# Recurrent mixer and top-4 mixture of 32 experts for 256 tokens

A Trainium2 kernel in raw Bass, and a series of changes to it. Each change is traced through the code, then its result is given.

The kernel mixes 256 tokens with 256 context tokens through a scan-based layer and then routes every token to 4 of 32 experts. In the expert part an item is one expert with up to 64 token slots, and each item streams 12 weight chunks through a ring of four slots that the Sync engine loads. The Scalar engine copies a chunk into whi as float32r, the Vector engine or, for chunks 2, 6 and 10, the Pool engine writes the remainder into wlo, and the Tensor engine multiplies the stationary tokens by both, two chunks to a sum, with the sums alternating between psum[4] and psum[5]. The Scalar engine empties those banks into zS and yS, fold uses psum[6], gather and spread use psum[7], and scatter accumulates in psum[0] to psum[3]. Counting semaphores such as hi_done, lo_dve, w_used, z_ready and y_ready, whose targets grow by a fixed number per item, order the engines.

## The inputs

The reference program's inputs, by name, type and shape:

~~~text
x: float32 [1, 256, 1024]
c: float32 [1, 1024]
ctx: float32 [1, 256, 1024]
c_ctx: float32 [1024]
w_mod: float32 [1, 1024, 6144]
b_mod: float32 [1, 6144]
norm_pre_mix: float32 [1, 1024]
norm_post_mix: float32 [1, 1024]
norm_pre_ffn: float32 [1, 1024]
norm_post_ffn: float32 [1, 1024]
w_in: float32 [1, 1024, 5120]
conv_w: float32 [1, 4, 1024]
conv_b: float32 [1, 1024]
lru_wa: float32 [1, 2, 4, 256, 256]
lru_ba: float32 [1, 2, 1024]
lru_wx: float32 [1, 2, 4, 256, 256]
lru_bx: float32 [1, 2, 1024]
lru_lambda: float32 [1, 2, 1024]
pool_w: float32 [1, 4, 256, 256]
pool_scale: float32 [1, 1024]
w_rnn_proj: float32 [1, 1024, 1024]
w_pool_proj: float32 [1, 1024, 1024]
w_out: float32 [1, 1024, 1024]
router_w: float32 [1, 1024, 32]
router_b: float32 [1, 32]
exp_w1: float32 [1, 32, 1024, 2048]
exp_b1: float32 [1, 32, 2048]
exp_w2: float32 [1, 32, 1024, 1024]
exp_b2: float32 [1, 32, 1024]
~~~

## The kernel

This version passes the check below. Parts that the changes do not touch are left out, as marked.

~~~python
from contextlib import ExitStack
import numpy as np
import concourse.bass as bass
from concourse import mybir
F32 = mybir.dt.float32
F32R = mybir.dt.float32r
I32 = mybir.dt.int32
U32 = mybir.dt.uint32
ALU = mybir.AluOpType
ACT = mybir.ActivationFunctionType
AX = mybir.AxisListType
ds = bass.ds
P = 128
D = 1024
KT = D // P
SEQ = 256
CTX = 256
TOK = CTX + SEQ
TT = SEQ // P
HEADS = 4
ROW = 64
ROWS = SEQ // ROW
PAD = 8
PROW = ROW + 2 * PAD
CONV = 4
E = 32
TOPK = 4
SLOTS = 64
MORE = 16
ITEMS = E + MORE
EPS = 1e-6
LIMIT = 7.0
ALPHA = 1.702
CHUNK = 256
CW = KT * CHUNK
RING = 4
BANK = 512
CPI = 12
HALF = 512
AHEAD = 5
SPLITS = 6
BLOCK_COL = [0, D, HALF, D + HALF]
POOL_LO = (2, 6, 10)
DVE_LO = tuple(c for c in range(CPI) if c not in POOL_LO)
ARENA = SPLITS * 2 * CW
# ... lines 46 to 48 left out
COL = {}
# ... lines 50 to 54 left out
NVEC = P + 64
# ... lines 56 to 72 left out
def build(nc, I, out):
    ctx = ExitStack()
    with ctx:
        def sb(name, shape, dt=F32):
            return ctx.enter_context(nc.sbuf_tensor(name, shape, dt))
        def sem(name):
            return ctx.enter_context(nc.semaphore(name))
# ... lines 80 to 89 left out
        psum = [ctx.enter_context(nc.psum_tensor(f"bank{b}", [P, BANK], F32)) for b in range(8)]
# ... lines 91 to 132 left out
        def colsum(q):
            o = 2 * CW + q * CHUNK if q < 8 else 10240 + (q - 8) * CHUNK
            return arena[:, o:o + CHUNK]
        o = 6144
        GP = 2 * ROWS * PROW
# ... lines 138 to 140 left out
        CP = CTX + CONV - 1
        o = 10240
        xrp = arena[:, o:o + KT * 2 * CP].rearrange("p (j s t) -> p j s t", j=KT, s=2)
        def tmp(n):
            a = 16384 + n * 1024
            return arena[:, a:a + 1024].rearrange("p (j t) -> p j t", j=2)
        thr, thi, tnh, dec, rt, amul, bb, hs = (tmp(n) for n in range(8))
        nrow = arena[:, 21504:24576].rearrange("p (r d) -> p r d", r=3)
        def alias(name, n, at):
            return nc.alloc_sbuf_tensor_at(name, [P, n], F32R, offset=at)
# ... lines 151 to 154 left out
        RB = bufB
# ... lines 156 to 178 left out
        xhl = alias("xhl", 1024, bufB_at + 4 * 2048)[:, :].rearrange("p (k q c) -> p k q c", k=KT, q=2)
        ahl = alias("ahl", 1024, bufB_at + 4 * 3072)[:, :].rearrange("p (k q c) -> p k q c", k=KT, q=2)
        zS = [gbuf[:, 1024 + q * 512:1536 + q * 512] for q in range(2)]
        yS = m2[:, 0:1024]
# ... lines 183 to 224 left out
        JOBS = len(read_at)
        def bank_of(kind, n):
            return psum[4 + number[kind, n] % 4]
        def cols(w, c):
            return w[:, c * CHUNK:(c + 1) * CHUNK].rearrange("(k p) n -> p k n", p=P)
        w_in, w_mod = I["w_in"][0], I["w_mod"][0]
        ROW_GROUP = [2, 4, 3, 5]
# ... lines 232 to 255 left out
        def chunk_of(kind, n):
            r = chunk_no[kind, n] % RING
            return ring[:, r * CW:(r + 1) * CW]
        def chunk_used(n):
            kind, m = next(key for key, c in chunk_no.items() if c == n)
            if kind == "lru":
                return gates_done, m + 1
            if kind in ("xr", "pw"):
                m += {"xr": 1, "pw": 3}[kind]
            return job_done, number[kind, m] + 1
        NF = len(chunks)
        def raw(c):
            r = (NF + c) % RING
            return ring[:, r * CW:(r + 1) * CW], ring_landed[r], per[r]
        def raw_wait(eng, i, c):
            _, landed_sem, base = raw(c)
            eng.wait_ge(landed_sem, i * (16 * CPI // RING) + (base + 16 * (c // RING + 1)))
        def lo_wait(eng, i, c):
            if c in POOL_LO:
                eng.wait_ge(lo_pool, i * len(POOL_LO) + (POOL_LO.index(c) + 1))
            else:
                eng.wait_ge(lo_dve, i * len(DVE_LO) + (DVE_LO.index(c) + 1))
        def expert_src(e, c):
            b, q = c // 2, c % 2
            w, col = (I["exp_w1"], BLOCK_COL[b]) if b < 4 else (I["exp_w2"], (b - 4) * HALF)
            return w[0, ds(e, 1), q * 512:(q + 1) * 512, col:col + HALF].rearrange("a (k p) n -> p (a k) n", p=P)
        def xrows(src):
            return src.broadcast_to([P, src.shape[-1]])
        block = ctx.enter_context(nc.Block())
        @block.sync
        def _(sp):
            def load_raw(e, c):
                dst, landed_sem, _ = raw(c)
                sp.dma_start(dst.rearrange("p (k n) -> p k n", k=4), expert_src(e, c)).then_inc(landed_sem, 16)
            for n, parts in enumerate(chunks):
                if n >= RING:
                    sp.wait_ge(*chunk_used(n - RING))
                for src, o in parts:
                    r = (n % RING) * CW + o
                    w = int(np.prod(src.shape)) // P
                    dst = ring[:, r:r + w]
                    if len(src.shape) == 4:
                        dst = dst.rearrange("p (g k n) -> p g k n", g=src.shape[1], k=src.shape[2])
                    else:
                        dst = dst.rearrange("p (k n) -> p k n", k=src.shape[1])
                    sp.dma_start(dst, src).then_inc(ring_landed[n % RING], 16)
# ... lines 302 to 310 left out
            for c in range(CPI):
                if c < RING:
                    sp.wait_ge(*chunk_used(NF + c - RING))
                else:
                    lo_wait(sp, 0, c - RING)
                load_raw(0, c)
            sp.wait_ge(items_ready, 1)
            last_item = sp.value_load(more[0:1, 0:1], min_val=0, max_val=MORE - 1) + (E - 1)
            with sp.Fori(1, last_item + 1) as i:
                e = sp.value_load(tabE[0:1, ds(i, 1)], min_val=0, max_val=E - 1)
                for c in range(CPI):
                    lo_wait(sp, i if c >= RING else i - 1, (c - RING) % CPI)
                    load_raw(e, c)
            for t in range(TT):
# ... lines 325 to 328 left out
        def _(pool):
            g = nc.gpsimd
            chain = [0]
            def link(ins):
                chain[0] += 1
                ins.then_inc(pool_chain, 1)
                pool.wait_ge(pool_chain, chain[0])
# ... lines 336 to 344 left out
            pool.wait_ge(consts_ready, 1)
            g.tensor_tensor(folder[:, :], ident[:, 0:SLOTS], ident[:, SLOTS:P], ALU.add)
            g.memset(xrp[:, :, :, 0:2], 0.0)
            g.memset(xrp[:, :, :, CP - 1:CP], 0.0)
# ... lines 349 to 359 left out
            def gmod_load(q):
                c = ROW_GROUP[q // 4] * 4 + q % 4
                pool.dma_start(gchunk[q % 2], cols(w_mod, c)).then_inc(gmod_landed[q % 2], 16)
            def gmod_sum(q):
                w = gchunk[q % 2]
                pool.wait_ge(gmod_landed[q % 2], 16 * (q // 2 + 1))
                sb_ = sT[:, :].rearrange("p (k s) -> p k s", s=2)[:, :, 0:1].broadcast_to([P, KT, CHUNK])
                link(g.tensor_tensor(w, w, sb_, ALU.mult))
                link(g.tensor_tensor(w[:, 0:4], w[:, 0:4], w[:, 4:8], ALU.add))
                link(g.tensor_tensor(w[:, 0:2], w[:, 0:2], w[:, 2:4], ALU.add))
                g.tensor_tensor(colsum(q), w[:, 0], w[:, 1], ALU.add).then_inc(sums_ready, 1)
                pool.wait_ge(sums_ready, q + 1)
                if q + 2 < 16:
                    gmod_load(q + 2)
# ... lines 374 to 403 left out
            def make_lo(i, c):
                raw_ap, _, _ = raw(c)
                pool.wait_ge(hi_done, i * CPI + (c + 1))
                g.tensor_tensor(wlo[c % SPLITS].rearrange("p k n -> p (k n)"), raw_ap,
                                whi[c % SPLITS].rearrange("p k n -> p (k n)").bitcast(F32),
                                ALU.subtract).then_inc(lo_pool, 1)
# ... lines 410 to 417 left out
        def _(pe):
            mm = nc.tensor.matmul
            job = [0]
            def start_job():
                m = job[0]
                if m >= 4:
                    reader, count = read_at[m - 4]
                    pe.wait_ge(read_act if reader == "A" else read_dve, count)
                return psum[4 + m % 4]
            def end_job(ins):
                job[0] += 1
                ins.then_inc(job_done, 1)
            def arrive(kind, n):
                c = chunk_no[kind, n]
                pe.wait_ge(ring_landed[c % RING], landed[c])
                return chunk_of(kind, n)
            pe.wait_ge(consts_ready, 1)
            pe.wait_ge(vecs_landed, 16 * 13)
            for kind, n, _ in plan:
# ... lines 437 to 466 left out
                elif kind == "mod":
                    w = arrive("mod", n).rearrange("p (k n) -> p k n", k=KT)
                    for k in range(KT):
                        last = mm(b[0:2, 0:CHUNK], sT[:, 2 * k:2 * k + 2], w[:, k, :], start=(k == 0), stop=(k == KT - 1))
                    end_job(last)
                elif kind == "mt":
# ... lines 473 to 480 left out
                elif kind == "xr":
                    w = arrive("xr", n - n % 2).rearrange("p (k n) -> p k n", k=KT)
                    j = n % 2
                    for k in range(KT):
                        last = mm(b[:, :], w[:, k, j * P:(j + 1) * P], uT[:, k, :], start=(k == 0), stop=(k == KT - 1))
                    end_job(last)
                elif kind in ("xp", "gg", "mr", "mp", "rp", "pp"):
# ... lines 488 to 493 left out
                    for j in range(2):
                        for k in range(KT):
                            last = mm(b[:, j * SEQ:(j + 1) * SEQ], w[:, k, j * P:(j + 1) * P], src[:, k, :],
                                      start=(k == 0), stop=(k == KT - 1))
                    end_job(last)
                elif kind == "pw":
# ... lines 500 to 503 left out
                    for j in range(2):
                        for k in range(2):
                            last = mm(b[:, j * SEQ:(j + 1) * SEQ], w[:, n, k, j * P:(j + 1) * P],
                                      xpp[:, n, k * ROWS:(k + 1) * ROWS, PAD:PAD + ROW], start=(k == 0), stop=(k == 1))
                    end_job(last)
                elif kind == "rs":
                    pe.wait_ge(sums_ready, 2 * n + 2)
                    for q in range(2):
                        last = mm(b[:, q * CHUNK:(q + 1) * CHUNK], ones[:, :], colsum(2 * n + q), start=True, stop=True)
                    end_job(last)
                elif kind == "wo":
# ... lines 515 to 517 left out
                    for t in range(TT):
                        for k in range(KT):
                            last = mm(b[:, t * CHUNK:(t + 1) * CHUNK], mgT[:, k, t * P:(t + 1) * P], w[:, k, :],
                                      start=(k == 0), stop=(k == KT - 1))
                    end_job(last)
                elif kind == "vt":
                    if n == 0:
                        pe.wait_ge(v_ready, TT)
                    for kk in range(2):
                        for t in range(TT):
                            k = 2 * n + kk
                            last = nc.tensor.transpose(b[:, kk * SEQ + t * P:kk * SEQ + (t + 1) * P],
                                                       vtok[:, t, k * P:(k + 1) * P], ident[:, :])
                    end_job(last)
                elif kind == "lg":
                    pe.wait_ge(read_act, read_at[number["vt", 2]][1])
                    pe.wait_ge(read_dve, read_at[number["vt", 3]][1])
                    for t in range(TT):
                        for k in range(KT):
                            last = mm(b[:, t * E:(t + 1) * E], vT[:, k, t * P:(t + 1) * P], rw[:, k * E:(k + 1) * E],
                                      start=(k == 0), stop=(k == KT - 1))
                    end_job(last)
                elif kind == "rk":
                    pe.wait_ge(mask_ready, 1)
                    mm(b[:, 0:E], upper[:, :], mask[:, 0, :], start=True, stop=True)
                    mm(b[:, E:2 * E], upper[:, :], mask[:, 1, :], start=True, stop=False)
                    mm(b[:, E:2 * E], ones[:, :], mask[:, 0, :], start=False, stop=True)
                    mm(b[:, 2 * E:3 * E], ones[:, :], mask[:, 0, :], start=True, stop=False)
                    end_job(mm(b[:, 2 * E:3 * E], ones[:, :], mask[:, 1, :], start=False, stop=True))
                elif kind == "ct":
                    pe.wait_ge(comb_ready, 1)
                    for t in range(TT):
                        last = nc.tensor.transpose(b[0:E, t * P:(t + 1) * P], comb_v[:, t, :], ident[:, :])
                    end_job(last)
            for reader, count in read_at[JOBS - 4:]:
                pe.wait_ge(read_act if reader == "A" else read_dve, count)
            pe.wait_ge(gates_read, 2 * HEADS)
            pe.wait_ge(late_landed, 16 * 4)
            def gather():
                for k in range(KT):
                    for t in range(TT):
                        last = mm(psum[7][:, k * SLOTS:(k + 1) * SLOTS], vtok[:, t, k * P:(k + 1) * P], sel[:, t, :],
                                  start=(t == 0), stop=(t == TT - 1))
                last.then_inc(gather_done, 1)
            def chunk(i, c, stat):
                if c < CPI:
                    b, q = c // 2, c % 2
                    pe.wait_ge(hi_done, i * CPI + (c + 1))
                    lo_wait(pe, i, c)
                    for k in range(4):
                        lhs = stat[:, 4 * q + k].rearrange("p q c -> p (q c)")
                        for w in (whi, wlo):
                            last = mm(psum[4 + b % 2][:, :], lhs, w[c % SPLITS][:, k, :],
                                      start=(q == 0 and k == 0 and w is whi), stop=(q == 1 and k == 3 and w is wlo))
                    last.then_inc(w_used, 1)
            def fold(i, b):
                pe.wait_ge(z_ready, i * 4 + (b + 1))
                o = (b % 2) * 256
                for f in range(4):
                    last = mm(psum[6][:, o + f * SLOTS:o + (f + 1) * SLOTS], zS[b % 2][:, f * P:(f + 1) * P],
                              folder[:, :], start=True, stop=True)
                last.then_inc(fold_done, 1)
            def spread():
                for t in range(TT):
                    last = nc.tensor.transpose(psum[7][:, t * P:(t + 1) * P], selw[:, t, :], ident[:, :])
                last.then_inc(gt_done, 1)
            def scatter():
                for t in range(TT):
                    for half in range(2):
                        last = mm(psum[2 * t + half][:, :], gt[:, t * P:(t + 1) * P], yS[:, half * 512:(half + 1) * 512],
                                  start=False, stop=False, skip_group_check=True)
                last.then_inc(scatter_done, 1)
            def item(i, first=False, last=False):
                pe.wait_ge(xhi_ready, i + 1)
                pe.wait_ge(xlo_ready, i + 1)
                if not first:
                    pe.wait_ge(y_ready, i * 2 - 1)
                chunk(i, 0, xhl)
                chunk(i, 1, xhl)
                if not first:
                    pe.wait_ge(y_ready, i * 2)
                chunk(i, 2, xhl)
                chunk(i, 3, xhl)
                fold(i, 0)
                if not first:
                    scatter()
                pe.wait_ge(selw_ready, i + 1)
                spread()
                chunk(i, 4, xhl)
                chunk(i, 5, xhl)
                pe.wait_ge(glu_ready, i * 2 + 1)
                fold(i, 1)
                chunk(i, 6, xhl)
                chunk(i, 7, xhl)
                pe.wait_ge(act_ready, i * 2 + 1)
                fold(i, 2)
                pe.wait_ge(ahi_ready, i * 2 + 1)
                pe.wait_ge(alo_ready, i * 2 + 1)
                chunk(i, 8, ahl)
                pe.wait_ge(glu_ready, i * 2 + 2)
                fold(i, 3)
                if not last:
                    pe.wait_ge(sel_ready, i + 2)
                    pe.wait_ge(gt_ready, i + 1)
                    gather()
                pe.wait_ge(ahi_ready, i * 2 + 2)
                pe.wait_ge(alo_ready, i * 2 + 2)
                chunk(i, 9, ahl)
                chunk(i, 10, ahl)
                chunk(i, 11, ahl)
            pe.wait_ge(sel_ready, 1)
            gather()
            pe.wait_ge(read_dve, read_at[number["ct", 0]][1])
            for t in range(TT):
                for half in range(2):
                    last = mm(psum[2 * t + half][:, :], combT[:, t * P:(t + 1) * P], b2s[:, half * 512:(half + 1) * 512],
                              start=True, stop=False, skip_group_check=True)
            last.then_inc(acc_init, 1)
            item(0, first=True)
            pe.wait_ge(items_ready, 1)
            last_item = pe.value_load(more[0:1, 0:1], min_val=0, max_val=MORE - 1) + (E - 1)
            with pe.Fori(1, last_item) as i:
                item(i)
            item(last_item, last=True)
            pe.wait_ge(y_ready, last_item * 2 + 2)
            pe.wait_ge(gt_ready, last_item + 1)
            scatter()
        @block.scalar
        def _(act):
# ... lines 647 to 661 left out
            def link(ins):
                chain[0] += 1
                ins.then_inc(act_chain, 1)
                act.wait_ge(act_chain, chain[0])
            def job_of(kind, n):
                act.wait_ge(job_done, number[kind, n] + 1)
                return bank_of(kind, n)
            act.wait_ge(read_dve, 1)
            a.activation(small[:, 0:16], vecT[:, 0:16], ACT.Tanh, scale=0.5).then_inc(silu_th, 1)
# ... lines 671 to 693 left out
            for s in range(2 * HEADS):
# ... lines 695 to 698 left out
                for j in range(2):
                    c = d * KT + 2 * h + j
                    a.activation(thr[:, j, :], psum[j][:, :], ACT.Tanh, bias=lamw[:, 64 + c:65 + c], scale=0.5)
                    ins = a.activation(thi[:, j, :], psum[2 + j][:, :], ACT.Tanh, bias=lamw[:, 80 + c:81 + c], scale=0.5)
                ins.then_inc(gates_read, 1)
                act.wait_ge(gates_read, s + 1)
# ... lines 705 to 712 left out
                if s < 4:
                    b = job_of("xp", s)
                    ins = a.activation(xpp[:, s, :, PAD:PAD + ROW], b[:, :].rearrange("p (r q) -> p r q", q=ROW), ACT.Copy)
                    ins.then_inc(read_act, 1)
                else:
                    b = job_of("gg", s - 4)
                    a.activation(gbuf[:, (s - 4) * 512:(s - 3) * 512], b[:, :], ACT.Copy).then_inc(read_act, 1)
# ... lines 720 to 725 left out
            for gi in range(4):
# ... lines 727 to 731 left out
                ins.then_inc(read_act, 1)
            def make_hi(i, c, used=True):
                raw_ap, _, _ = raw(c)
                raw_wait(act, i, c)
                if used:
                    act.wait_ge(w_used, i * CPI + (c + 1 - SPLITS))
                a.activation(whi[c % SPLITS].rearrange("p k n -> p (k n)"), raw_ap, ACT.Copy).then_inc(hi_done, 1)
            act.wait_ge(job_done, number["rp", 3] + 1)
            for c in range(4):
# ... lines 741 to 743 left out
                ins.then_inc(read_act, 1)
                act.wait_ge(read_act, read_at[number["wo", c]][1])
                for t in range(TT):
                    a.activation(bufB[:, t * CHUNK:(t + 1) * CHUNK], mlat[:, t, c * CHUNK:(c + 1) * CHUNK], ACT.Square,
                                 accum_out=small[:, 64 + 4 * t + c:65 + 4 * t + c]).then_inc(ssq2_ready, 1)
                act.wait_ge(ssq2_ready, 2 * c + 2)
                if c == 2:
                    make_hi(0, 0, used=False)
            act.wait_ge(var2, 1)
            a.activation(stat[:, 16:18], stat[:, 14:16], ACT.Sqrt).then_inc(root2, 1)
            make_hi(0, 1, used=False)
            for t in range(TT):
                act.wait_ge(x1_ready, t + 1)
                a.activation(bufB[:, t * D:(t + 1) * D], x1[:, t, :], ACT.Square,
                             accum_out=stat[:, 20 + t:21 + t]).then_inc(ssq3_ready, 1)
            act.dma_start(b2s, I["exp_b2"][0]).then_inc(late_landed, 16)
            act.wait_ge(var3, 1)
            a.activation(stat[:, 24:26], stat[:, 22:24], ACT.Sqrt).then_inc(root3, 1)
            make_hi(0, 2, used=False)
            make_hi(0, 3, used=False)
            for n in (0, 2):
                b = job_of("vt", n)
                ins = a.activation(m2[:, n * 512:(n + 1) * 512], b[:, :], ACT.Copy)
                ins.then_inc(read_act, 1)
            make_hi(0, 4, used=False)
            act.wait_ge(neg_max, 1)
            for t in range(TT):
                a.activation(ew[:, t, :], mx[:, t, 0:TOPK], ACT.Exp, bias=stat[:, 28 + t:29 + t],
                             accum_out=stat[:, 30 + t:31 + t]).then_inc(exps_ready, 1)
            def take_tokens(n):
                act.wait_ge(gather_done, n)
                a.activation(xhl[:, :, 0, :], psum[7][:, :].rearrange("p (k c) -> p k c", k=KT),
                             ACT.Copy).then_inc(xhi_ready, 1)
            def take_block(i, c):
                b = c // 2
                act.wait_ge(w_used, i * CPI + (c + 1))
                dst = zS[b % 2] if b < 4 else yS[:, (b - 4) * 512:(b - 3) * 512]
                a.activation(dst, psum[4 + b % 2][:, :], ACT.Copy).then_inc(z_ready if b < 4 else y_ready, 1)
            def sigmoid(i, p):
                act.wait_ge(glu_ready, i * 2 + (p + 1))
                a.activation(sg, glu, ACT.Sigmoid, scale=ALPHA).then_inc(sig_ready, 1)
            def act_hi(i, p):
                act.wait_ge(act_ready, i * 2 + (p + 1))
                a.activation(ahl[:, 4 * p:4 * p + 4, 0, :], actf.rearrange("p (f c) -> p f c", f=4),
                             ACT.Copy).then_inc(ahi_ready, 1)
            def item(i, last=False):
                def ahead(c):
                    n = c + AHEAD
                    if n < CPI:
                        make_hi(i, n)
                    elif not last:
                        make_hi(i + 1, n - CPI)
                ahead(0)
                ahead(1)
                take_block(i, 1)
                ahead(2)
                ahead(3)
                take_block(i, 3)
                sigmoid(i, 0)
                act.wait_ge(gt_done, i + 1)
                a.activation(gt, psum[7][:, 0:SEQ], ACT.Copy).then_inc(gt_ready, 1)
                ahead(4)
                ahead(5)
                take_block(i, 5)
                act_hi(i, 0)
                ahead(6)
                ahead(7)
                take_block(i, 7)
                sigmoid(i, 1)
                ahead(8)
                act_hi(i, 1)
                if not last:
                    take_tokens(i + 2)
                ahead(9)
                take_block(i, 9)
                ahead(10)
                ahead(11)
                take_block(i, 11)
            take_tokens(1)
            item(0)
            act.wait_ge(items_ready, 1)
            last_item = act.value_load(more[0:1, 0:1], min_val=0, max_val=MORE - 1) + (E - 1)
            with act.Fori(1, last_item) as i:
                item(i)
            item(last_item, last=True)
            act.wait_ge(scatter_done, last_item + 1)
            for t in range(TT):
                for half in range(2):
                    a.activation(gbuf[:, 0:512], psum[2 * t + half][:, :], ACT.Square,
                                 accum_out=small[:, 32 + 2 * t + half:33 + 2 * t + half]).then_inc(ssq4_ready, 1)
                    act.wait_ge(ssq4_ready, 2 * t + half + 1)
            act.wait_ge(var4, 1)
            a.activation(small[:, 40:42], small[:, 38:40], ACT.Sqrt).then_inc(root4, 1)
        @block.vector
        def _(dve):
            v = nc.vector
            chain = [0]
            def link(ins):
                chain[0] += 1
                ins.then_inc(dve_chain, 1)
                dve.wait_ge(dve_chain, chain[0])
            def job_of(kind, n):
                dve.wait_ge(job_done, number[kind, n] + 1)
                return bank_of(kind, n)
            def col(name, n=0, w=1):
                return vecT[:, COL[name] + n:COL[name] + n + w]
            dve.wait_ge(consts_ready, 2)
            pos = slotno[:, 0:ROW]
            for gi, w in enumerate((2, 4, 8, 16)):
                q = icnt[:, gi * ROW:(gi + 1) * ROW]
                t = m2[:, 0:ROW]
                link(v.tensor_scalar(t, pos, -1.0, float(ROW), ALU.mult, ALU.add))
                link(v.tensor_scalar(t, t, w / 2.0, None, ALU.min))
                link(v.tensor_scalar(q, pos, w / 2.0, None, ALU.min))
                link(v.tensor_tensor(q, q, t, ALU.add))
            v.reciprocal(icnt[:, :], icnt[:, :]).then_inc(consts_ready, 1)
# ... lines 860 to 863 left out
            L = lambda n: lamw[:, 16 * n:16 * n + 16]
# ... lines 865 to 928 left out
            for s in range(2 * HEADS):
# ... lines 930 to 943 left out
                for j in range(2):
                    ca, cb = amul[:, j, CTX:TOK], bb[:, j, CTX:TOK]
                    if d:
                        ca, cb = ca[:, ::-1], cb[:, ::-1]
                    o = hs[:, j, CTX:TOK] if d else hT[:, 2 * h + j, :]
                    ins = v.tensor_tensor_scan(o, ca, cb, hs[:, j, CTX - 1:CTX], ALU.mult, ALU.add)
                if d:
# ... lines 951 to 981 left out
            def make_lo(i, c):
                if c in DVE_LO:
                    raw_ap, _, _ = raw(c)
                    dve.wait_ge(hi_done, i * CPI + (c + 1))
                    v.tensor_tensor(wlo[c % SPLITS].rearrange("p k n -> p (k n)"), raw_ap,
                                    whi[c % SPLITS].rearrange("p k n -> p (k n)").bitcast(F32),
                                    ALU.subtract).then_inc(lo_dve, 1)
# ... lines 989 to 993 left out
            dve.wait_ge(xres_landed, 16)
            for t in range(TT):
                link(v.scalar_tensor_tensor(mlat[:, t, :], mlat[:, t, :], stat[:, 18 + t:19 + t], rows[:, 0, :],
                                            ALU.mult, ALU.mult))
                v.tensor_tensor(x1[:, t, :], x1[:, t, :], mlat[:, t, :], ALU.add).then_inc(x1_ready, 1)
            make_lo(0, 0)
            dve.wait_ge(ssq3_ready, TT)
            v.tensor_scalar(stat[:, 22:24], stat[:, 20:22], 1.0 / D, EPS, ALU.mult, ALU.add).then_inc(var3, 1)
            dve.wait_ge(root3, 1)
            link(v.reciprocal(stat[:, 26:28], stat[:, 24:26]))
            for t in range(TT):
                link(v.scalar_tensor_tensor(vtok[:, t, :], x1[:, t, :], stat[:, 26 + t:27 + t], rows[:, 1, :],
                                            ALU.mult, ALU.mult))
                v.tensor_tensor(vtok[:, t, :], vtok[:, t, :], rows[:, 2, :], ALU.add).then_inc(v_ready, 1)
            for n in (1, 3):
                b = job_of("vt", n)
                ins = v.tensor_copy(m2[:, n * 512:(n + 1) * 512], b[:, :])
                ins.then_inc(read_dve, 1)
            for c in (1, 3, 4):
                make_lo(0, c)
            b = job_of("lg", 0)
            rbb = rb[:, :].rearrange("p (t e) -> p t e", t=1).broadcast_to([P, TT, E])
            ins = v.tensor_tensor(lg, b[:, 0:64].rearrange("p (t e) -> p t e", t=TT), rbb, ALU.add)
            ins.then_inc(read_dve, 1)
            dve.wait_ge(read_dve, read_at[number["lg", 0]][1])
            for t in range(TT):
                ins = v.max(mx[:, t, :], lg[:, t, :])
            link(ins)
            v.tensor_scalar(stat[:, 28:30], mx[:, :, 0], -1.0, None, ALU.mult).then_inc(neg_max, 1)
            for t in range(TT):
                ins = v.max_index(ixu[:, 8 * t:8 * t + 8], mx[:, t, :], lg[:, t, :])
            link(ins)
            link(v.tensor_copy(ixf, ixu[:, :].rearrange("p (t k) -> p t k", t=TT)))
            ib = ecol[:, 0:E].rearrange("p (k e) -> p k e", k=1).broadcast_to([P, TOPK, E])
            for t in range(TT):
                xb = ixf[:, t, 0:TOPK].rearrange("p (k e) -> p k e", e=1).broadcast_to([P, TOPK, E])
                ins = v.tensor_tensor(oh[:, t], ib, xb, ALU.is_equal)
# ... lines 1031 to 1048 left out
            def one_hot(e, r):
                for t in range(TT):
                    ins = v.tensor_scalar(sel[:, t, :], slotno[:, ds(r * 128, SLOTS)], rank[:, ds(e + t * E, 1)], None,
                                          ALU.is_equal)
                ins.then_inc(sel_ready, 1)
            def weighted(e, r):
                for t in range(TT):
                    ins = v.tensor_scalar(selw[:, t, :], slotno[:, ds(r * 128, 128)], rank[:, ds(e + t * E, 1)],
                                          comb[:, ds(e + t * E, 1)], ALU.is_equal, ALU.mult)
                ins.then_inc(selw_ready, 1)
            one_hot(0, 0)
            weighted(0, 0)
            def take_tokens(n):
                dve.wait_ge(xhi_ready, n)
                v.tensor_tensor(xhl[:, :, 1, :], psum[7][:, :].rearrange("p (k c) -> p k c", k=KT),
                                xhl[:, :, 0, :].bitcast(F32), ALU.subtract).then_inc(xlo_ready, 1)
            b = job_of("ct", 0)
            v.tensor_copy(combT, b[0:E, 0:SEQ]).then_inc(read_dve, 1)
            take_tokens(1)
            for r in range(3):
                ins = v.tensor_scalar(ovr[:, r, :], cnt, float(SLOTS * (r + 1)), None, ALU.is_gt)
            link(ins)
            link(v.tensor_reduce(ovs, ovr.rearrange("p r e -> p e r"), AX.X, ALU.add))
# ... lines 1072 to 1090 left out
            CH = 6
            def item(i, last=False):
                def step(ins, n):
                    ins.then_inc(dve_chain, 1)
                    dve.wait_ge(dve_chain, i * CH + (base + n))
                def ahead(c):
                    n = c + AHEAD
                    if n < CPI:
                        make_lo(i, n)
                    elif not last:
                        make_lo(i + 1, n - CPI)
                def biased(p, half, dst):
                    dve.wait_ge(fold_done, i * 4 + (2 * p + half + 1))
                    bias = b1T[:, ds(e0 * 16 + (8 * half + 4 * p), 4)].rearrange("p (f c) -> p f c", c=1).broadcast_to(
                        [P, 4, SLOTS])
                    step(v.tensor_tensor(dst.rearrange("p (f c) -> p f c", f=4),
                                         psum[6][:, half * 256:half * 256 + 256].rearrange("p (f c) -> p f c", f=4),
                                         bias, ALU.add), 3 * p + half + 1)
                def gate(p):
                    biased(p, 0, glu)
                    v.tensor_scalar(glu, glu, LIMIT, None, ALU.min).then_inc(glu_ready, 1)
                def linear(p):
                    dve.wait_ge(glu_ready, i * 2 + (p + 1))
                    biased(p, 1, lin)
                    dve.wait_ge(sig_ready, i * 2 + (p + 1))
                    v.tensor_scalar(lin, lin, LIMIT, -LIMIT, ALU.min, ALU.max)
                    step(v.tensor_tensor(sg, glu, sg, ALU.mult), 3 * p + 3)
                    v.scalar_tensor_tensor(actf, lin, 1.0, sg, ALU.add, ALU.mult).then_inc(act_ready, 1)
                def act_lo(p):
                    dve.wait_ge(ahi_ready, i * 2 + (p + 1))
                    v.tensor_tensor(ahl[:, 4 * p:4 * p + 4, 1, :], actf.rearrange("p (f c) -> p f c", f=4),
                                    ahl[:, 4 * p:4 * p + 4, 0, :].bitcast(F32), ALU.subtract).then_inc(alo_ready, 1)
                e0 = dve.value_load(tabE[0:1, ds(i, 1)], min_val=0, max_val=E - 1)
                if not last:
                    e1 = dve.value_load(tabE[0:1, ds(i + 1, 1)], min_val=0, max_val=E - 1)
                    r1 = dve.value_load(tabR[0:1, ds(i + 1, 1)], min_val=0, max_val=3)
                ahead(0)
                if not last:
                    one_hot(e1, r1)
                ahead(1)
                ahead(2)
                ahead(3)
                gate(0)
                ahead(4)
                linear(0)
                act_lo(0)
                if not last:
                    dve.wait_ge(gt_done, i + 1)
                    weighted(e1, r1)
                ahead(5)
                ahead(6)
                gate(1)
                ahead(7)
                linear(1)
                act_lo(1)
                ahead(8)
                if not last:
                    take_tokens(i + 2)
                ahead(9)
                ahead(10)
                ahead(11)
            item(0)
            with dve.Fori(1, last_item) as i:
                item(i)
            item(last_item, last=True)
            dve.wait_ge(ssq4_ready, 4)
            fs = small[:, 32:36].rearrange("p (t h) -> p t h", t=TT)
            tail = [0]
            def then(ins):
                tail[0] += 1
                ins.then_inc(tail_chain, 1)
                dve.wait_ge(tail_chain, tail[0])
# ... lines 1163 to 1166 left out
            for t in range(TT):
                for half in range(2):
                    r = slice(half * 512, (half + 1) * 512)
                    ins = v.scalar_tensor_tensor(m2[:, r], psum[2 * t + half][:, :], small[:, 42 + t:43 + t],
                                                 rows[:, 3, r], ALU.mult, ALU.mult)
                then(ins)
                v.tensor_tensor(x1[:, t, :], x1[:, t, :], m2[:, 0:D], ALU.add).then_inc(out_ready, 1)
                dve.wait_ge(out_ready, t + 1)
_INS = ["x", "c", "ctx", "c_ctx", "w_mod", "b_mod", "norm_pre_mix", "norm_post_mix", "norm_pre_ffn",
# ... lines 1176 to 1178 left out
def kernel(**inputs):
    import concourse.bacc as bacc
    from concourse.bass_utils import run_bass_kernel_spmd
    nc = bacc.Bacc("TRN2", target_bir_lowering=False, num_devices=1)
    arrays, aps = {}, {}
    for name in _INS:
        a = np.ascontiguousarray(inputs[name])
        arrays[f"in_{name}"] = a
        aps[name] = nc.dram_tensor(f"in_{name}", a.shape, mybir.dt.from_np(a.dtype), kind="ExternalInput").ap()
    out = nc.dram_tensor("out", (1, SEQ, D), F32, kind="ExternalOutput").ap()
    build(nc, aps, out)
    r = run_bass_kernel_spmd(nc, [arrays], core_ids=[0])
    return r.results[0]["out"]
~~~

## The check

Each version is built for the chip and then run in the instruction-level simulator with its race detector on. The run must end, and the outputs must be finite and agree with the reference within bounds. A version can fail by a data race (a PSUM bank conflict among them), a semaphore race, a deadlock, NaN or inf, wrong values, a read of memory that it has not written, or a refusal by the build. The simulator fills memory that was never written with NaN and refuses most reads of bytes that still belong to an earlier tile.

## Change 1, to the kernel above

This one passes the check and is taken as given; a later change starts from it.

~~~diff
--- before.py
+++ after.py
@@ -772,7 +772,7 @@
                              accum_out=stat[:, 30 + t:31 + t]).then_inc(exps_ready, 1)
             def take_tokens(n):
                 act.wait_ge(gather_done, n)
-                a.activation(xhl[:, :, 0, :], psum[7][:, :].rearrange("p (k c) -> p k c", k=KT),
+                a.activation(xhl[:, :, 0, :], psum[6 + 1][:, :].rearrange("p (k c) -> p k c", k=KT),
                              ACT.Copy).then_inc(xhi_ready, 1)
             def take_block(i, c):
                 b = c // 2
~~~

## Change 2, to the kernel above

~~~diff
--- before.py
+++ after.py
@@ -1009,7 +1009,7 @@
                 b = job_of("vt", n)
                 ins = v.tensor_copy(m2[:, n * 512:(n + 1) * 512], b[:, :])
                 ins.then_inc(read_dve, 1)
-            for c in (1, 3, 4):
+            for c in range(1, AHEAD):
                 make_lo(0, c)
             b = job_of("lg", 0)
             rbb = rb[:, :].rearrange("p (t e) -> p t e", t=1).broadcast_to([P, TT, E])
~~~

The vector engine's prologue loop over make_lo(0, c) now runs over range(1, AHEAD) instead of the tuple (1, 3, 4). Two things are to be checked: whether lo_dve is still raised exactly once per DVE_LO chunk and in that order, and whether wlo for chunk 2 is written by the Pool engine alone.

AHEAD is 5, so the loop visits 1, 2, 3 and 4. `DVE_LO` holds the chunks outside POOL_LO = (2, 6, 10): 0, 1, 3, 4, 5, 7, 8, 9 and 11. The wait, the subtraction and the increment in the vector engine's `make_lo` all stand under `if c in DVE_LO:`, so c = 2 emits none of them. `make_lo(0, 0)` has brought `lo_dve` to 1, and chunks 1, 3 and 4 bring it to 2, 3 and 4. `lo_wait` asks for `DVE_LO.index(c) + 1`, which is 2, 3 and 4 for these chunks. `ahead(0)` in `item(0)` goes on with chunk 5, index 4, count 5. Each chunk raises the semaphore once and in order.

For chunk 2, `lo_wait` looks at `lo_pool`, which the Pool engine's `make_lo` raises after writing `wlo[2]`. The vector engine writes that slot only for chunk 8, since 8 % SPLITS is 2. That write waits for `hi_done` 9, and `make_hi(0, 8)` waits for `w_used` 8 + 1 - 6 = 3, when the matmuls of chunk 2 are over. Chunk 2's remainder has one writer.

Verdict: it passes the check.

Result: the version passed the check.

## Change 3, to the kernel above

This one passes the check and is taken as given; a later change starts from it.

~~~diff
--- before.py
+++ after.py
@@ -759,13 +759,14 @@
             act.dma_start(b2s, I["exp_b2"][0]).then_inc(late_landed, 16)
             act.wait_ge(var3, 1)
             a.activation(stat[:, 24:26], stat[:, 22:24], ACT.Sqrt).then_inc(root3, 1)
-            make_hi(0, 2, used=False)
-            make_hi(0, 3, used=False)
+            for c in range(2, min(4, AHEAD)):
+                make_hi(0, c, used=False)
             for n in (0, 2):
                 b = job_of("vt", n)
                 ins = a.activation(m2[:, n * 512:(n + 1) * 512], b[:, :], ACT.Copy)
                 ins.then_inc(read_act, 1)
-            make_hi(0, 4, used=False)
+            for c in range(4, AHEAD):
+                make_hi(0, c, used=False)
             act.wait_ge(neg_max, 1)
             for t in range(TT):
                 a.activation(ew[:, t, :], mx[:, t, 0:TOPK], ACT.Exp, bias=stat[:, 28 + t:29 + t],
~~~

## Change 4, on top of change 1

~~~diff
--- before.py
+++ after.py
@@ -556,7 +556,7 @@
             def gather():
                 for k in range(KT):
                     for t in range(TT):
-                        last = mm(psum[7][:, k * SLOTS:(k + 1) * SLOTS], vtok[:, t, k * P:(k + 1) * P], sel[:, t, :],
+                        last = mm(psum[6][:, k * SLOTS:(k + 1) * SLOTS], vtok[:, t, k * P:(k + 1) * P], sel[:, t, :],
                                   start=(t == 0), stop=(t == TT - 1))
                 last.then_inc(gather_done, 1)
             def chunk(i, c, stat):
~~~

The gather function on the tensor engine now writes its matmul results to psum[6] instead of psum[7]. Two things are to be checked: whether biased has finished reading the fold results in psum[6] before gather writes there, and whether both take_tokens functions read the bank that gather fills.

`fold(i, 3)` writes columns 256:512 of psum[6] and raises `fold_done` to 4i + 4. `biased(1, 1)` on the vector engine waits for that count and then reads those columns. Behind the fold, the tensor engine waits only for `sel_ready` i + 2 and `gt_ready` i + 1 before `gather`. The first is raised by `one_hot` between `ahead(0)` and `ahead(1)`, the second by the scalar engine's copy of `gt`; neither depends on `biased(1, 1)`. In item 0 the 16 matmuls of `gather` enter bank 6, with k = 4 to 7 covering the very columns being read. Nothing orders them against the vector engine. The Trainium skill's page "PSUM — Partial Sum Buffer" names a TensorE write and a VectorE read of one bank and quadrant at once a collision, so this is a data race.

Both `take_tokens` functions read bank 7, as `psum[6 + 1]` and `psum[7]`, and `gather` no longer fills it. `take_tokens(1)` would copy what an earlier job left there. That second fault spoils only values, which are compared after the run, so the race in item 0 comes first.

Verdict: it fails with a data race.

Result: the version failed with a data race.

~~~text
PsumBankConflict: PSUM bank conflict (core 0): DVE READ(bank6) and the earlier PE WRITE(bank6) both use PSUM bank 6, partitions 0-31, and nothing orders them: the earlier instruction is PE instruction #885 and engine DVE is only synchronized with PE instructions through #875. Two engines may not access one 2048-byte PSUM bank within the same 32-partition quadrant at the same time, reads included and whether or not their bytes overlap (here partitions 0-127 on PE and 0-127 on DVE): the bank is one single-ported RAM per partition and the hardware does not arbitrate. On trn2 the NEFF runs to completion and NRT reports TRAINIUM_NC_ERROR_TYPE_PSUM_COLLISION (NRT_EXEC_COMPLETED_WITH_ERR, code 1004), a colliding read can return corrupted data and a colliding Activation or DVE write is mostly dropped; measured for every pairing of a PE write, an Activation read or write and a DVE read or write in one block, clean across quadrants and across banks. Order the two with a semaphore wait, or put them on different banks. (neuron-cc's scheduler fences such pairs, in a pass concourse does not run; Tile serializes the accesses to each PSUM bank.)
[cut]
~~~

## Change 5, on top of change 3

~~~diff
--- before.py
+++ after.py
@@ -275,8 +275,10 @@
                 eng.wait_ge(lo_pool, i * len(POOL_LO) + (POOL_LO.index(c) + 1))
             else:
                 eng.wait_ge(lo_dve, i * len(DVE_LO) + (DVE_LO.index(c) + 1))
+        def block_of(c):
+            return (c // 2, c % 2) if c < 8 else (4 + c % 2, (c - 8) // 2)
         def expert_src(e, c):
-            b, q = c // 2, c % 2
+            b, q = block_of(c)
             w, col = (I["exp_w1"], BLOCK_COL[b]) if b < 4 else (I["exp_w2"], (b - 4) * HALF)
             return w[0, ds(e, 1), q * 512:(q + 1) * 512, col:col + HALF].rearrange("a (k p) n -> p (a k) n", p=P)
         def xrows(src):
@@ -561,7 +563,7 @@
                 last.then_inc(gather_done, 1)
             def chunk(i, c, stat):
                 if c < CPI:
-                    b, q = c // 2, c % 2
+                    b, q = block_of(c)
                     pe.wait_ge(hi_done, i * CPI + (c + 1))
                     lo_wait(pe, i, c)
                     for k in range(4):
@@ -616,13 +618,13 @@
                 chunk(i, 8, ahl)
                 pe.wait_ge(glu_ready, i * 2 + 2)
                 fold(i, 3)
+                chunk(i, 9, ahl)
                 if not last:
                     pe.wait_ge(sel_ready, i + 2)
                     pe.wait_ge(gt_ready, i + 1)
                     gather()
                 pe.wait_ge(ahi_ready, i * 2 + 2)
                 pe.wait_ge(alo_ready, i * 2 + 2)
-                chunk(i, 9, ahl)
                 chunk(i, 10, ahl)
                 chunk(i, 11, ahl)
             pe.wait_ge(sel_ready, 1)
@@ -776,7 +778,7 @@
                 a.activation(xhl[:, :, 0, :], psum[7][:, :].rearrange("p (k c) -> p k c", k=KT),
                              ACT.Copy).then_inc(xhi_ready, 1)
             def take_block(i, c):
-                b = c // 2
+                b, _ = block_of(c)
                 act.wait_ge(w_used, i * CPI + (c + 1))
                 dst = zS[b % 2] if b < 4 else yS[:, (b - 4) * 512:(b - 3) * 512]
                 a.activation(dst, psum[4 + b % 2][:, :], ACT.Copy).then_inc(z_ready if b < 4 else y_ready, 1)
@@ -816,8 +818,8 @@
                 if not last:
                     take_tokens(i + 2)
                 ahead(9)
-                take_block(i, 9)
                 ahead(10)
+                take_block(i, 10)
                 ahead(11)
                 take_block(i, 11)
             take_tokens(1)
@@ -1010,7 +1012,7 @@
                 b = job_of("vt", n)
                 ins = v.tensor_copy(m2[:, n * 512:(n + 1) * 512], b[:, :])
                 ins.then_inc(read_dve, 1)
-            for c in (1, 3, 4):
+            for c in range(1, AHEAD):
                 make_lo(0, c)
             b = job_of("lg", 0)
             rbb = rb[:, :].rearrange("p (t e) -> p t e", t=1).broadcast_to([P, TT, E])
@@ -1132,8 +1134,8 @@
                 ahead(2)
                 ahead(3)
                 gate(0)
+                linear(0)
                 ahead(4)
-                linear(0)
                 act_lo(0)
                 if not last:
                     dve.wait_ge(gt_done, i + 1)
@@ -1141,8 +1143,8 @@
                 ahead(5)
                 ahead(6)
                 gate(1)
+                linear(1)
                 ahead(7)
-                linear(1)
                 act_lo(1)
                 ahead(8)
                 if not last:
~~~

A helper block_of reorders the exp_w2 chunks, chunk 9 moves ahead of gather, take_block(i, 10) replaces take_block(i, 9), and the vector engine runs linear before ahead(4) and ahead(7). Two things are to be checked: whether psum[5] has been drained by take_block(i, 7) when chunk 9 starts, and whether neither linear call waits on work that needs the make_lo now behind it.

`block_of` maps chunks 8, 9, 10 and 11 to (4, 0), (5, 0), (4, 1) and (5, 1), so chunk 9 opens a sum in psum[5] with ahl[:, 0:4]. That half was awaited before chunk 8. Block 3 leaves psum[5] through `take_block(i, 7)`, which raises `z_ready` to 4i + 4. `fold(i, 3)` waits for this count, and chunk 9 stands behind it, so the bank is drained. Chunk 10 closes psum[4] at `w_used` 12i + 11, the target of `take_block(i, 10)`; chunk 11 closes psum[5] at 12i + 12. `y_ready` still frees psum[4] first.

`linear(0)` waits for `fold(i, 1)`, behind chunks 4 and 5, and for `sigmoid(i, 0)`, behind make_hi of chunks 5 to 8. The tensor engine first uses chunk 9's remainder behind `fold(i, 3)`, and Sync first waits for it to load chunk 1 of the next item. `linear(1)` waits for that fold, behind chunks 6 to 8, and for `sigmoid(i, 1)`, behind make_hi of chunks 9 to 11 and `make_hi(i + 1, 0)`. The last one's raw slot frees with chunk 8's remainder, made in `ahead(3)`. Neither call needs the make_lo now behind it.

Verdict: it passes the check.

Result: the version passed the check.

## Change 6, to the kernel above

~~~diff
--- before.py
+++ after.py
@@ -275,8 +275,10 @@
                 eng.wait_ge(lo_pool, i * len(POOL_LO) + (POOL_LO.index(c) + 1))
             else:
                 eng.wait_ge(lo_dve, i * len(DVE_LO) + (DVE_LO.index(c) + 1))
+        def block_of(c):
+            return (c // 2, c % 2) if c < 8 else (4 + c % 2, (c - 8) // 2)
         def expert_src(e, c):
-            b, q = c // 2, c % 2
+            b, q = block_of(c)
             w, col = (I["exp_w1"], BLOCK_COL[b]) if b < 4 else (I["exp_w2"], (b - 4) * HALF)
             return w[0, ds(e, 1), q * 512:(q + 1) * 512, col:col + HALF].rearrange("a (k p) n -> p (a k) n", p=P)
         def xrows(src):
~~~

A helper block_of is added, and expert_src uses it to pick the weight block and half that each chunk loads. Two things are to be checked: whether chunk multiplies the data of chunks 9 and 10 by the matching half of ahl into the matching bank, and whether chunks 0 to 7 still load the blocks they loaded before.

For chunk 9, `block_of` returns (4 + 1, 0): `expert_src` loads rows 0:512 and columns 512:1024 of exp_w2. For chunk 10 it returns (4, 1), rows 512:1024 and columns 0:512. `chunk` still computes `b, q = c // 2, c % 2`. Chunk 9 is there b = 4, q = 1, so ahl[:, 4:8], the activations for rows 512:1024, multiplies weights of rows 0:512 and columns 512:1024, and the product is added into psum[4]. Chunk 10 is b = 5, q = 0, so ahl[:, 0:4] multiplies rows 512:1024 and columns 0:512 into psum[5]. Both products pair the wrong rows and land in the wrong output half. `take_block(i, 9)` and `take_block(i, 11)` copy these sums into yS for every item.

Chunks 0 to 7 satisfy `c < 8`, where `block_of` returns `(c // 2, c % 2)`, so the exp_w1 blocks are the ones loaded before. The shapes, the ring slots and the counts of `hi_done`, `lo_dve` and `w_used` do not depend on which block is loaded, so every engine runs to its end. The output carries half of each expert's second product wrongly.

Verdict: it gives wrong values.

Result: the version gave wrong values.

~~~text
output 0 (1, 256, 1024): relative error 7.651e-01 (under 2e-2 is asked for); farthest at (0, 157, 950): 8.596426010131836 for -7.47121524810791
~~~

## Change 7, on top of change 5

~~~diff
--- before.py
+++ after.py
@@ -778,7 +778,7 @@
                 a.activation(xhl[:, :, 0, :], psum[7][:, :].rearrange("p (k c) -> p k c", k=KT),
                              ACT.Copy).then_inc(xhi_ready, 1)
             def take_block(i, c):
-                b, _ = block_of(c)
+                b = c // 2
                 act.wait_ge(w_used, i * CPI + (c + 1))
                 dst = zS[b % 2] if b < 4 else yS[:, (b - 4) * 512:(b - 3) * 512]
                 a.activation(dst, psum[4 + b % 2][:, :], ACT.Copy).then_inc(z_ready if b < 4 else y_ready, 1)
~~~

In the scalar engine's take_block, the block number is computed as c // 2 instead of being taken from block_of. Two things are to be checked: whether the bank that take_block(i, 10) copies holds a finished sum when w_used reaches its count, and whether the two late take_block calls fill both halves of yS.

In the version it starts from, `block_of` puts chunk 10 in block 4 and chunk 11 in block 5. Chunk 10's last matmul closes the sum in psum[4] and raises `w_used` to 12i + 11, the count for which `take_block(i, 10)` waits. With `b = c // 2` that call now has b = 5 and reads `psum[4 + b % 2]`, which is psum[5]. Chunk 11 follows chunk 10 on the tensor engine with eight matmuls into psum[5], and only the last of them raises `w_used` to 12i + 12. In item 0 the scalar engine waits for 11, so its read and chunk 11's writes are unordered in one bank. The Trainium skill's page "PSUM — Partial Sum Buffer" lists a TensorE write with a ScalarE read of one bank and quadrant as a collision, so this is a data race.

`take_block(i, 11)` also has b = 5, so both calls write yS[:, 512:1024]. psum[4] is never copied out for block 4, and yS[:, 0:512] keeps other contents of m2 for `scatter`. `y_ready` still rises twice, and the race in item 0 is met before any comparison.

Verdict: it fails with a data race.

Result: the version failed with a data race.

~~~text
PsumBankConflict: PSUM bank conflict (core 0): Activation READ(bank5) and the earlier PE WRITE(bank5) both use PSUM bank 5, partitions 0-31, and nothing orders them: the earlier instruction is PE instruction #915 and engine Activation is only synchronized with PE instructions through #907. Two engines may not access one 2048-byte PSUM bank within the same 32-partition quadrant at the same time, reads included and whether or not their bytes overlap (here partitions 0-127 on PE and 0-127 on Activation): the bank is one single-ported RAM per partition and the hardware does not arbitrate. On trn2 the NEFF runs to completion and NRT reports TRAINIUM_NC_ERROR_TYPE_PSUM_COLLISION (NRT_EXEC_COMPLETED_WITH_ERR, code 1004), a colliding read can return corrupted data and a colliding Activation or DVE write is mostly dropped; measured for every pairing of a PE write, an Activation read or write and a DVE read or write in one block, clean across quadrants and across banks. Order the two with a semaphore wait, or put them on different banks. (neuron-cc's scheduler fences such pairs, in a pass concourse does not run; Tile serializes the accesses to each PSUM bank.)
[cut]
~~~
